# A change to a kernel

A Trainium2 kernel in Tile for eight cores. Each change is traced through the code before it is run; then its result is given, and at the end why.

## The inputs

From the reference program:

~~~python
D_MODEL = 2048
BATCH = 1
SEQ = 256
DEPTH = 1
CONV_CH = D_MODEL // 2
CONV_K = 31
HEAD_DIM = 128
HEADS_PER_GROUP = 4
DILATED_GROUPS = ((128, 1), (512, 4), (2048, 16))
N_GROUPS = len(DILATED_GROUPS)
N_ATTN_HEADS = HEADS_PER_GROUP * N_GROUPS
ATTN_WIDTH = N_ATTN_HEADS * HEAD_DIM
ATTN_OUT_WIDTH = HEADS_PER_GROUP * HEAD_DIM
BAND_BLOCK = 128
OFF_Q = 2 * CONV_CH
OFF_K = OFF_Q + ATTN_WIDTH
OFF_V = OFF_K + ATTN_WIDTH
OFF_G = OFF_V + ATTN_WIDTH
IN_COLS = OFF_G + 2 * D_MODEL
PEER_HEADS = 8
PEER_NKEYS = 128
PEER_EXPERTS = PEER_NKEYS * PEER_NKEYS
PEER_TOPK = 16
PEER_QDIM = 256
PEER_HALF = PEER_QDIM // 2
PEER_CHUNK = 128
EPS = 1e-6
kernel_name = "hybrid_conv_dilatedattn_peer_adaln"
_drawn_inputs = setup_float32
def setup_float32(seed: int = 0) -> dict:
    key = jax.random.key(0)
    ks = jax.random.split(key, 24)
    D, L = D_MODEL, DEPTH
    nrm = lambda k, shape, s: jax.random.normal(k, shape, jnp.float32) * s
    return {
        "x": nrm(ks[0], (BATCH, SEQ, D), 1.0),
        "c": nrm(ks[1], (BATCH, D), 1.0),
        "norm1_g": 1.0 + nrm(ks[2], (L, D), 0.02),
        "norm2_g": 1.0 + nrm(ks[3], (L, D), 0.02),
        "w_ada": nrm(ks[4], (L, D, 6 * D), 0.5 * D ** -0.5),
        "b_ada": nrm(ks[5], (L, 6 * D), 0.01),
        "w_in": nrm(ks[6], (L, D, IN_COLS), D ** -0.5),
        "conv_dw": nrm(ks[7], (L, CONV_K, CONV_CH), CONV_K ** -0.5),
        "conv_db": nrm(ks[8], (L, CONV_CH), 0.01),
        "conv_ln_g": 1.0 + nrm(ks[9], (L, CONV_CH), 0.02),
        "conv_ln_b": nrm(ks[10], (L, CONV_CH), 0.01),
        "w_conv_out": nrm(ks[11], (L, CONV_CH, D), CONV_CH ** -0.5),
        "b_conv_out": nrm(ks[12], (L, D), 0.01),
        "q_norm_g": 1.0 + nrm(ks[13], (L, N_ATTN_HEADS, HEAD_DIM), 0.02),
        "k_norm_g": 1.0 + nrm(ks[14], (L, N_ATTN_HEADS, HEAD_DIM), 0.02),
        "w_attn_o": nrm(ks[15], (L, ATTN_OUT_WIDTH, D), ATTN_OUT_WIDTH ** -0.5),
        "w_out": nrm(ks[16], (L, D, D), D ** -0.5),
        "peer_w_q": nrm(ks[17], (L, D, PEER_HEADS * PEER_QDIM), D ** -0.5),
        "peer_sub_keys": nrm(ks[18], (L, PEER_HEADS, 2, PEER_NKEYS, PEER_HALF), PEER_HALF ** -0.5),
        "peer_w_up": nrm(ks[19], (L, PEER_EXPERTS, D), D ** -0.5),
        "peer_w_down": nrm(ks[20], (L, PEER_EXPERTS, D), PEER_HEADS ** -0.5),
    }
def setup_float32(seed=0):
    import zlib
    import numpy as np
    out = dict(_drawn_inputs(seed))
    spreads = {}
    factors = {'norm1_g': 8.0,
     'norm2_g': 22.509,
     'b_ada': 6.273,
     'conv_db': 35.296,
     'conv_ln_g': 25.219,
     'conv_ln_b': 52.955,
     'b_conv_out': 37.258,
     'q_norm_g': 8.0,
     'k_norm_g': 8.0}
    for name, (base, spread) in spreads.items():
        noise = np.random.default_rng([zlib.crc32(name.encode()), seed]).standard_normal(out[name].shape)
        drawn = base * np.exp(spread * noise) if base else spread * noise
        out[name] = __import__('jax').numpy.asarray(drawn.astype(out[name].dtype))
    for name, factor in factors.items():
        out[name] = (out[name] * factor).astype(out[name].dtype)
    return out
def setup_inputs():
    return {k: jnp.asarray(v).astype(jnp.bfloat16) for k, v in setup_float32(0).items()}
~~~

## The kernel

This version passes the check below. Parts that the changes do not touch are left out, as marked.

~~~python
import contextlib
import concourse.bass as bass
from concourse import mybir
from concourse.masks import make_identity
G8 = [list(range(8))]
E8 = ("core_a", "core_b", "hbm")
F32 = mybir.dt.float32
F16 = mybir.dt.float16
BF = mybir.dt.bfloat16
I32 = mybir.dt.int32
U32 = mybir.dt.uint32
A = mybir.ActivationFunctionType
O = mybir.AluOpType
AX = mybir.AxisListType
EPS = 1e-6
DEPTH = 4
# ... lines 17 to 33 left out
def exchange(tc, items):
    with tc.collective(replica_groups=G8, shared_outs=[it[0] for it in items], sems=len(items)) as cc:
        incs = []
        for sem, (o, i, kind, pat) in zip(cc.sems, items):
            incs.append(cc.remote_dma_broadcast_einops(o, i, remote_sem=sem, **{kind: pat}))
# ... lines 39 to 44 left out
def _body(tc, ins, outs):
    nc = tc.nc
    V, S, P, T = nc.vector, nc.scalar, nc.gpsimd, nc.tensor
    flight, holds = [], []
    def behind(i, other, why):
        tc.add_manual_dep(i.ins, other.ins.name, mybir.DependencyInfo(mybir.DependencyClass.Sync, mybir.DependencyReason.DATA), reason=why)
    depth = [DEPTH]
    def load(out, in_):
        i = nc.sync.dma_start(out=out, in_=in_)
        if len(flight) >= depth[0]:
            behind(i, flight[-depth[0]], "load depth")
        while holds:
            behind(i, holds.pop(), "exchange first")
        flight.append(i)
    def rsqrt(o, x_, tmp, n):
        V.tensor_single_scalar(tmp[:, 0:n].bitcast(I32), x_.bitcast(I32), 1, op=O.arith_shift_right)
        V.tensor_scalar(o.bitcast(I32), tmp[:, 0:n].bitcast(I32), -1.0, 1597463007.0, op0=O.mult, op1=O.add)
        for _ in range(2):
            V.tensor_tensor(tmp[:, 0:n], o, o, op=O.mult)
            V.scalar_tensor_tensor(tmp[:, 0:n], tmp[:, 0:n], -0.5, x_, op0=O.mult, op1=O.mult)
            V.scalar_tensor_tensor(o, tmp[:, 0:n], 1.5, o, op0=O.add, op1=O.mult)
    out = outs[0]
    with contextlib.ExitStack() as es:
        cst = es.enter_context(tc.sbuf_pool(name="cst", bufs=1))
        big = es.enter_context(tc.sbuf_pool(name="big", bufs=1))
        upp = es.enter_context(tc.sbuf_pool(name="upp", bufs=1))
        act = es.enter_context(tc.sbuf_pool(name="act", bufs=1))
        sm = es.enter_context(tc.sbuf_pool(name="sm", bufs=1))
        ps = es.enter_context(tc.psum_pool(name="ps", bufs=1))
        K = 1024
        def pa(name, bufs=4):
            return ps.tile([128, 512], F32, name=name, tag="a", bufs=bufs)
        def ptr(name, dt=F16):
            return ps.tile([128, 1024], dt, name=name, tag="t", bufs=2)
        def pss(name, shape=(128, 512), dt=F32):
            return ps.tile(list(shape), dt, name=name, tag="s", bufs=2)
        xv = ins["x"][0].rearrange("(a p) d -> p a d", p=128)
        x = act.tile([128, 2, 2048], BF, name="x", offset=0)
        cT = cst.tile([128, 16], BF, name="cT")
        nc.scalar.dma_start(out=cT[:], in_=ins["c"][0].rearrange("(p j) -> p j", p=128))
        for a_ in range(2):
            nc.scalar.dma_start(out=x[:, a_, :], in_=xv[:, a_, :])
        wada = ins["w_ada"][0].rearrange("(p j) n -> p j n", p=128)
        ada = [upp.tile([128, 16, 256], BF, name=f"ada{c}", offset=c * 8 * K) for c in range(5)]
# ... lines 89 to 94 left out
        vecA = cst.tile([16, 128], BF, name="vecA")
        sdma(out=vecA[:], in_=ins["norm1_g"][0].rearrange("(j p) -> j p", p=128))
        bad = cst.tile([6, 256], BF, name="bad")
        sdma(out=bad[:], in_=ins["b_ada"][0].rearrange("(ch f) -> ch f", ch=6)[:, bass.ds(pid * 256, 256)])
        load_ada(1)
        vecB = cst.tile([34, 128], BF, name="vecB")
# ... lines 101 to 111 left out
        wg = big.tile([128, 2, 16, 128], BF, name="wg", offset=0)
        wqk = big.tile([128, 16, 512], BF, name="wqk", offset=8 * K)
        wv = big.tile([128, 16, 256], BF, name="wv", offset=24 * K)
        wgt = big.tile([128, 2, 16, 256], BF, name="wgt", offset=32 * K)
# ... lines 116 to 120 left out
        vecC = cst.tile([8, 128], BF, name="vecC")
        sdma(out=vecC[0:2, :], in_=ins["norm2_g"][0].rearrange("(j p) -> j p", p=128))
        sdma(out=vecC[2:4, :], in_=ins["b_conv_out"][0].rearrange("(j p) -> j p", p=128))
        sdma(out=vecC[4:6, :], in_=ins["q_norm_g"][0, bass.ds(unit * 2, 2), :])
        sdma(out=vecC[6:8, :], in_=ins["k_norm_g"][0, bass.ds(unit * 2, 2), :])
        skey = sm.tile([128, 2, 128], BF, name="skey")
# ... lines 127 to 130 left out
        wao = big.tile([128, 4, 256], BF, name="wao", offset=60 * K)
        load(wao[:], ins["w_attn_o"][0].rearrange("(r p) n -> p r n", p=128))
        wco = big.tile([128, 8, 256], BF, name="wco", offset=56 * K)
        for h in range(2):
            load(wco[:, h * 4:h * 4 + 4], ins["w_conv_out"][0].rearrange("(r p) n -> p r n", p=128)[:, h * 4:h * 4 + 4])
        xo = sm.tile([128, 2, 256], BF, name="xo")
        sdma(out=xo[:], in_=xv[:, :, bass.ds(pid * 256, 256)])
# ... lines 138 to 140 left out
        id32 = cst.tile([128, 128], F32, name="id32")
        make_identity(nc, id32[:])
        iota = cst.tile([128, 128], F16, name="iota")
# ... lines 144 to 146 left out
        id16 = cst.tile([128, 128], F16, name="id16")
        V.tensor_copy(id16[:], id32[:])
        idb = cst.tile([128, 128], BF, name="idb")
        V.tensor_copy(idb[:], id32[:])
        ones = cst.tile([128, 128], F32, name="ones")
        V.memset(ones[:], 1.0)
        wrm = cst.tile([128, 512], BF, name="wrm")
        V.memset(wrm[:], 0.5)
        def warm(n, pool=pa):
            pw = pool("pw")
            for _ in range(n):
                T.matmul(pw[:], idb[:], wrm[:], start=True, stop=True)
# ... lines 159 to 161 left out
        S.activation(th[:], cT[:], A.Tanh, scale=0.5)
        sc_ = sm.tile([128, 16], F32, name="sc_")
        V.scalar_tensor_tensor(sc_[:], th[:], 1.0, cT[:], op0=O.add, op1=O.mult)
        sil = cst.tile([128, 16, 2], F16, name="sil")
# ... lines 166 to 170 left out
        for a_ in range(2):
            S.activation(xsc[:, 0, :], x[:, a_, 0:1024], A.Square, accum_out=xss[:, 0, a_:a_ + 1])
            V.scalar_tensor_tensor(xsc[:, 1, :], x[:, a_, 1024:2048], 1.0, x[:, a_, 1024:2048], op0=O.mult, op1=O.mult,
                                   accum_out=xss[:, 1, a_:a_ + 1])
# ... lines 175 to 177 left out
        V.tensor_tensor(xs1[:], xss[:, 0, :], xss[:, 1, :], op=O.add)
        V.tensor_scalar(xs1[:], xs1[:], 1.0 / 2048, EPS, op0=O.mult, op1=O.add)
        rsqrt(xr[:], xs1[:], rtmp, 2)
        for a_ in range(2):
            V.tensor_scalar(xn[:, a_, :], x[:, a_, :], xr[:, a_:a_ + 1], None, op0=O.mult)
        mod = cst.tile([128, 6, 2], F32, name="mod")
        vTA = cst.tile([128, 28], F32, name="vTA")
        g1 = vTA[:, 0:16]
        badas = []
        def vectors():
            vpa = ptr("vpa", BF)
            T.transpose(vpa[:, 0:16], vecA[:], idb[0:16, 0:16])
            for ct in range(2):
                T.transpose(vpa[:, 64 + 6 * ct:70 + 6 * ct], bad[:, ct * 128:(ct + 1) * 128], idb[0:6, 0:6])
            S.copy(vTA[:, 0:16], vpa[:, 0:16])
            S.copy(vTA[:, 16:28], vpa[:, 64:76])
            badas.append(vTA[:, 16:28].rearrange("p (ct ch) -> p ch ct", ct=2))
        def gemv(chs, name, between=None, then=lambda: None):
            n = len(chs)
            gp = pss(name)
# ... lines 198 to 209 left out
            V.tensor_tensor(mv, mv, gv[:, :, 1], op=O.add)
            V.tensor_tensor(mod[:, c0:c0 + n, :], mod[:, c0:c0 + n, :], bada[:, c0:c0 + n, :], op=O.add)
        gemv([0, 1], "gp1", then=vectors)
        vps = ptr("vps", BF)
        T.transpose(vps[:, 0:34], vecB[:], idb[0:34, 0:34])
        vT = cst.tile([128, 42], F32, name="vT")
        V.tensor_copy(vT[:, 0:34], vps[:, 0:34])
        lnh = cst.tile([128, 2], F32, name="lnh")
        V.tensor_scalar(lnh[:], vT[:, 32:34], 0.5, None, op0=O.mult)
        dg = upp.tile([128, 31, 128], BF, name="dg", offset=48 * K)
        def taps(k0, k1):
            for k in range(k0, k1):
                V.tensor_scalar(dg[:, k, :], idb[:], vT[:, k:k + 1], 0.5, op0=O.mult, op1=O.mult)
        taps(0, 12)
        xT = []
        for q in range(4):
            pt = ps.tile([128, 4, 256], F16, name=f"xT{q}", tag="a", bufs=4)
            for j in range(4):
                for a_ in range(2):
                    T.transpose(pt[:, j, a_ * 128:(a_ + 1) * 128], xn[:, a_, (q * 4 + j) * 128:(q * 4 + j + 1) * 128], id16[:])
            xT.append(pt)
# ... lines 231 to 233 left out
        V.scalar_tensor_tensor(a1[:].rearrange("p (r c) -> p r c", r=8), m1r[:, :, 2:4], 1.0,
                               g1.rearrange("p (r c) -> p r c", r=8), op0=O.add, op1=O.mult)
        korder = [0, 4, 1, 5, 2, 6, 3, 7, 8, 12, 9, 13, 10, 14, 11, 15]
        hT = act.tile([128, 16, 256], F16, name="hT", offset=16 * K)
        for j in korder:
            src = xT[j // 4][:, j % 4, :]
            sh = m1r[:, j // 2, j % 2:j % 2 + 1]
            if j // 4 % 2 == 0:
                V.tensor_scalar(hT[:, j, :], src, a1[:, j:j + 1], sh, op0=O.mult, op1=O.add)
            else:
                S.activation(hT[:, j, :], src, A.Identity, scale=a1[:, j:j + 1], bias=sh)
        qss = sm.tile([128, 2, 4], F32, name="qss")
        qn = upp.tile([128, 2, 512], F16, name="qn", offset=56 * K)
# ... lines 247 to 252 stand in the diff
                T.matmul(pg[:, i * 256:(i + 1) * 256], wg[:, i, k, :], hT[:, k, :], start=(n == 0), stop=(n == 15))
        tg = sm.tile([128, 256], F32, name="tg")
        S.activation(tg[:], pg[:, 256:512], A.Tanh, scale=0.5)
        taps(12, 20)
        V.scalar_tensor_tensor(u[:, 30:286], tg[:], 1.0, pg[:, 0:256], op0=O.add, op1=O.mult)
        taps(20, 31)
        pqk = [pa("pqk0"), None]
        def qk(a_, n0, n1):
            for n in range(n0, n1):
                k = korder_q[n]
                T.matmul(pqk[a_][:], hT[:, k, a_ * 128:(a_ + 1) * 128], wqk[:, k, :], start=(n == 0), stop=(n == 15))
        def qksq(a_):
            for i in range(4):
                S.activation(sq_[:, i % 2, :], pqk[a_][:, i * 128:(i + 1) * 128], A.Square, accum_out=qss[:, a_, i:i + 1])
        def qnorm(a_):
            V.tensor_scalar(qss[:, a_, :], qss[:, a_, :], 1.0 / 128, EPS, op0=O.mult, op1=O.add)
            rsqrt(qr[:, a_, :], qss[:, a_, :], rtmp, 4)
            for c in range(4):
                o_, i_, r_ = qn[:, a_, c * 128:(c + 1) * 128], pqk[a_][:, c * 128:(c + 1) * 128], qr[:, a_, c:c + 1]
                if a_ == 0:
                    V.tensor_scalar(o_, i_, r_, None, op0=O.mult)
                else:
                    S.activation(o_, i_, A.Identity, scale=r_)
        korder_q = list(range(16))
        qk(0, 0, 4)
        pc = pa("pc")
        for k in range(31):
            T.matmul(pc[:, 0:256], dg[:, k, :], u[:, k:k + 256], start=(k == 0), stop=(k == 30))
# ... lines 281 to 287 stand in the diff
        for g, m in ((1, 3), (2, 15)):
            V.tensor_single_scalar(dtmp[:], dist[:], m, op=O.bitwise_and)
            V.tensor_scalar(msk[:, g, :], dtmp[:], 0.0, None, op0=O.is_equal)
        V.tensor_scalar(msk[:, 0, :], dist[:], 128.0, None, op0=O.is_le)
        for g in range(3):
            V.scalar_tensor_tensor(msk[:, g, :], dist[:], 0.0, msk[:, g, :], op0=O.is_ge, op1=O.mult)
# ... lines 294 to 301 stand in the diff
        exchange(tc, [(str_[:], cst_s[:], "repeat", "R p f -> S (R p) f")])
        pqk[1] = pa("pqk1")
        qk(1, 0, 8)
        qnorm(0)
        pls = pss("pls")
        for a_ in range(2):
            for t_ in range(2):
# ... lines 309 to 319 stand in the diff
            for i in range(4):
                T.transpose(pt[:, i * 128:(i + 1) * 128], qn[:, a_, i * 128:(i + 1) * 128], id16[:])
            sl = slice(a_ * 128, (a_ + 1) * 128)
            for i in range(2):
                S.activation(qkT[:, i, sl], pt[:, i * 128:(i + 1) * 128], A.Identity, scale=qkg[:, i:i + 1])
            S.copy(qkT[:, 2:4, sl], pt[:, 256:512].rearrange("p (i t) -> p i t", i=2))
        qkturn(0)
        qksq(1)
        st = sm.tile([128, 2, 2], F32, name="st")
        V.tensor_scalar(st[:].rearrange("p a b -> p (a b)"), pls[:, 0:4], 1.0 / 1024, None, op0=O.mult)
        m2 = sm.tile([128, 2], F32, name="m2")
        V.tensor_tensor(m2[:], st[:, :, 0], st[:, :, 0], op=O.mult)
        V.tensor_tensor(m2[:], st[:, :, 1], m2[:], op=O.subtract)
        V.tensor_scalar(m2[:], m2[:], 0.0, EPS, op0=O.max, op1=O.add)
# ... lines 334 to 339 left out
        pr = upp.tile([128, 4, 256], F16, name="pr", offset=58 * K)
        prT = upp.tile([128, 4, 256], F16, name="prT", offset=60 * K)
# ... lines 342 to 344 left out
        def vproj(a_, k0=0, k1=16):
            if k0 == 0:
                pv[a_] = pa(f"pv{a_}")
            for k in range(k0, k1):
                T.matmul(pv[a_][:, 0:256], hT[:, k, a_ * 128:(a_ + 1) * 128], wv[:, k, :], start=(k == 0), stop=(k == 15))
            if k1 == 16:
                S.copy(vv[:, a_, :], pv[a_][:, 0:256])
        def score(ix):
            a_, j = ix // 2, ix % 2
            w = 128 * (a_ + 1)
            p_ = pss(f"psc{ix}")
            T.matmul(p_[:, 0:w], qkT[:, j, a_ * 128:(a_ + 1) * 128], qkT[:, 2 + j, 0:w], start=True, stop=True)
            V.tensor_tensor(sb_[:, ix, 0:w], p_[:, 0:w], bias[:, a_, 0:w], op=O.add)
            V.reduce_max(md[a_][:, 2 * j:2 * j + 1], sb_[:, ix, 0:w], axis=AX.X)
            V.tensor_scalar(nm[:, ix:ix + 1], md[a_][:, 2 * j:2 * j + 1], -1.0, None, op0=O.mult)
            S.activation(pr[:, ix, 0:w], sb_[:, ix, 0:w], A.Exp, bias=nm[:, ix:ix + 1], accum_out=md[a_][:, 2 * j + 1:2 * j + 2])
# ... lines 361 to 363 left out
        def probT(ix):
            a_ = ix // 2
            pt = ptr(f"ptp{ix}")
            for kk in range(a_ + 1):
                T.transpose(pt[:, kk * 128:(kk + 1) * 128], pr[:, ix, kk * 128:(kk + 1) * 128], id16[:])
            S.copy(prT[:, ix, 0:(a_ + 1) * 128], pt[:, 0:(a_ + 1) * 128])
        def attnv(a_):
            po[a_] = pa(f"po{a_}")
            for j in range(2):
                for kk in range(a_ + 1):
                    T.matmul(po[a_][:, j * 128:(j + 1) * 128], prT[:, a_ * 2 + j, kk * 128:(kk + 1) * 128], vv[:, kk, j * 128:(j + 1) * 128],
                             start=(kk == 0), stop=(kk == a_))
        exs, fos = [], []
        def merge(a_):
            m6 = mdr[a_][:, 0:6, :].rearrange("p (g b) (j t) -> p t g b j", b=2, t=2)
            M = sm.tile([128, 2, 2], F32, name=f"M{a_}")
            V.reduce_max(M[:], m6[:, 0].rearrange("p g b j -> p b j g"), axis=AX.X)
# ... lines 381 to 386 stand in the diff
            V.reduce_sum(zz[:], zs[:].rearrange("p g b j -> p b j g"), axis=AX.X)
            V.reciprocal(zz[:], zz[:])
            fo = sm.tile([128, 2], F32, name=f"fo{a_}")
            V.tensor_tensor(fo[:], ex[:].rearrange("p g b j -> p (g b) j")[:, bass.ds(unit, 1), :].rearrange("p a j -> p (a j)"),
                            zz[:, bass.ds(par, 1), :].rearrange("p a j -> p (a j)"), op=O.mult)
            of = sm.tile([128, 2, 128], F16, name=f"of{a_}")
            for j in range(2):
                V.tensor_scalar(of[:, j, :], po[a_][:, j * 128:(j + 1) * 128], fo[:, j:j + 1], None, op0=O.mult)
            return of
        orr = [None, None]
        def send_o(a_, of):
            pot = ptr(f"pot{a_}")
            for j in range(2):
                T.transpose(pot[:, j * 128:(j + 1) * 128], of[:, j, :], id16[:])
            oT = sm.tile([128, 256], F16, name=f"oT{a_}")
            S.copy(oT[:], pot[:, 0:256])
            orr[a_] = act.tile([128, 8, 256], F16, name=f"orr{a_}", offset=(8 + 4 * a_) * K)
            exchange(tc, [(orr[a_][:], oT[:], "repeat", "R p f -> S p R f")])
        pgt = [None, None]
        tgt = [None, None]
        def gate(a_, i, cts=(0, 1)):
            if i == 0 and 0 in cts:
                pgt[a_] = pa(f"pgt{a_}")
            for ct in cts:
                c = i * 2 + ct
                for k in range(16):
                    T.matmul(pgt[a_][:, c * 128:(c + 1) * 128], wgt[:, i, k, ct * 128:(ct + 1) * 128], hT[:, k, a_ * 128:(a_ + 1) * 128],
                             start=(k == 0), stop=(k == 15))
            if i == 1 and 1 in cts:
                tgt[a_] = act.tile([128, 512], F32, name=f"tgt{a_}", offset=(24 + 2 * a_) * K)
                S.activation(tgt[a_][:], pgt[a_][:], A.Tanh, scale=0.5)
        vproj(0, 0, 8)
# ... lines 419 to 426 stand in the diff
        ln1 = big.tile([128, 256], F32, name="ln1", offset=6 * K)
        V.tensor_tensor(ln1[:], cv[:, 0, :], plb[:, 0:256], op=O.mult)
        V.tensor_tensor(ln1[:], ln1[:], plb[:, 256:512], op=O.subtract)
        V.tensor_scalar(ln1[:], ln1[:], lnh[:, 0:1], lnh[:, 1:2], op0=O.mult, op1=O.add)
        ln2 = big.tile([128, 256], F32, name="ln2", offset=7 * K)
        S.activation(ln2[:], ln1[:], A.Tanh)
        uf = sm.tile([128, 256], F16, name="uf")
# ... lines 434 to 460 stand in the diff
        raw = []
        def load_up(q):
            off = (8, 16, 24, 32, 40, 0, 56, 48)[q] * K
            if q in PEQ:
                t = big.tile([128, 2, 2048], BF, name=f"upr{q}", offset=off)
                raw.append(t)
                for i in range(2):
                    for h in range(2):
                        e = q * 2 + i
                        load(t[:, i, h * 1024:(h + 1) * 1024], ins["peer_w_up"][0, e * 128:(e + 1) * 128, h * 1024:(h + 1) * 1024])
                return
            t = big.tile([128, 8, 512], BF, name=f"upr{q}", offset=off)
            raw.append(t)
            for b in range(4):
                load(t[b * 32:(b + 1) * 32], ins["peer_w_up"][0, q * 256:(q + 1) * 256, b * 512:(b + 1) * 512].rearrange("(g e) f -> e g f", g=8))
        upT = []
        PEQ = (3,)
        def up_turn():
            e = len(upT)
            if e // 2 in PEQ:
                t = upp.tile([128, 16, 128], BF, name=f"upT{e}", offset=e * 4 * K)
                for h in range(2):
                    pt = ptr(f"ptu{e}_{h}", BF)
                    for k in range(8):
                        T.transpose(pt[:, k * 128:(k + 1) * 128], raw[e // 2][:, e % 2, h * 8 + k:2048:16], idb[:])
                    S.copy(t[:, h * 8:h * 8 + 8, :].rearrange("p a b -> p (a b)"), pt[:])
                upT.append([t[:, k, :] for k in range(16)])
                return
            t = upp.tile([128, 8, 4, 32], I32, name=f"upT{e}", offset=e * 4 * K)
            src = raw[e // 2][:, (e % 2) * 4:(e % 2) * 4 + 4, :].rearrange("p g f -> p (g f)").bitcast(I32)
            V.transpose(t[:].rearrange("p c g e -> p g c e"), src.rearrange("p (g i c) -> p g c i", g=4, i=32))
            v = t[:].rearrange("p c g e -> p (c g e)").bitcast(BF).rearrange("p (c n s) -> p c s n", c=8, s=2)
            upT.append([v[:, k // 2, k % 2, :] for k in range(16)])
        mr = [None, None]
        pyc = [None, None]
        def conv_out(a_):
            pyc[a_] = pa(f"pyc{a_}")
            for ct in range(2):
                for r in range(8):
                    T.matmul(pyc[a_][:, ct * 128:(ct + 1) * 128], wco[:, r, ct * 128:(ct + 1) * 128], ur[:, r, a_ * 128:(a_ + 1) * 128],
                             start=(r == 0), stop=(r == 7))
        yc = [act.tile([128, 256], F32, name=f"yc{a_}", offset=(4 + a_) * K) for a_ in range(2)]
        ya = [act.tile([128, 256], F32, name=f"ya{a_}", offset=(6 + a_) * K) for a_ in range(2)]
        def conv_gate(a_):
# ... lines 505 to 520 stand in the diff
            mr[a_] = act.tile([128, 8, 256], F16, name=f"mr{a_}", offset=(16 + 4 * a_) * K)
# ... lines 522 to 534 stand in the diff
        modr = sm.tile([128, 2, 256], F32, name="modr")
        v2 = sm.tile([128, 2, 2], F32, name="v2")
        V.scalar_tensor_tensor(v2[:, 1], mod[:, 4, :], 1.0, vT[:, 34:36], op0=O.add, op1=O.mult)
        V.tensor_scalar(v2[:, 0], mod[:, 2, :], 0.5, None, op0=O.mult)
# ... lines 539 to 545 stand in the diff
                for l in range(2):
                    T.matmul(pmb[:, (i * 2 + ct) * 128:(i * 2 + ct + 1) * 128], vh[:, l, i, ct:ct + 1].to_broadcast([128, 128]), id16[:],
                             start=(l == 0), stop=(l == 1))
        S.copy(modr[:].rearrange("p a b -> p (a b)"), pmb[:])
        psh = pss("psh")
        for ct in range(2):
            T.matmul(psh[0:1, ct * 128:(ct + 1) * 128], mod[:, 3, ct:ct + 1], id32[:], start=True, stop=True)
        shr = sm.tile([1, 256], F32, name="shr")
        S.copy(shr[:], psh[0:1, 0:256])
# ... lines 555 to 562 stand in the diff
        def project(a_):
# ... lines 564 to 597 stand in the diff
            T.transpose(skp[:, a_ * 128:(a_ + 1) * 128], skey[:, a_, :], idb[:])
        S.copy(skT[:].rearrange("p a b -> p (a b)"), skp[:, 0:256])
        warm(4)
        h2 = act.tile([128, 16, 260], F16, name="h2", offset=24 * K)
        V.memset(h2[:, :, 129:130], 0.0)
        def norm2(a_):
            r2 = sm.tile([128, 2], F32, name=f"r2{a_}")
            V.reduce_sum(r2[:, 1:2], ssr[a_][:], axis=AX.X)
            V.tensor_scalar(r2[:, 1:2], r2[:, 1:2], 1.0 / 2048, EPS, op0=O.mult, op1=O.add)
            rsqrt(r2[:, 0:1], r2[:, 1:2], rtmp, 1)
            pnb = pss(f"pnb{a_}")
            T.matmul(pnb[:, 0:128], r2[:, 0:1].to_broadcast([128, 128]), id32[:], start=True, stop=True)
            rs = sm.tile([128, 128], F16, name=f"rs{a_}")
            V.tensor_copy(rs[:], pnb[:, 0:128])
            V.tensor_tensor(h2[:, :, 130 * a_:130 * a_ + 128], xr2[a_][:], rs[:].unsqueeze(1).to_broadcast([128, 16, 128]), op=O.mult)
            if a_ == 0:
                V.tensor_copy(h2[:, :, 128], sh2r[:])
# ... lines 615 to 619 left out
        def query(a_):
            if a_ == 0:
                pq.extend([pa("pq0"), pa("pq1")])
            for i in range(2):
                for k in range(16):
                    T.matmul(pq[i][:, span[a_]], wq[:, k, i * 128:(i + 1) * 128], h2[:, k, span[a_]], start=(k == 0), stop=(k == 15))
                if a_ == 0:
                    S.copy(qb[:, i:i + 1], pq[i][:, 128:129])
                S.activation(qT[:, i, a_ * 128:(a_ + 1) * 128], pq[i][:, 130 * a_:130 * a_ + 128], A.Identity, bias=qb[:, i:i + 1])
        def keyscore(a_):
            psc = pss(f"pscore{a_}")
            for i in range(2):
                T.matmul(psc[:, i * 128:(i + 1) * 128], qT[:, i, a_ * 128:(a_ + 1) * 128], skT[:, i, :], start=True, stop=True)
            S.copy(sc[:, a_ * 2:a_ * 2 + 2, :].rearrange("p a b -> p (a b)"), psc[:, 0:256])
        ga = act.tile([128, 16, 256], F16, name="ga", offset=16 * K)
        ub = sm.tile([128, 16], F32, name="ub")
        def up_half(e, a_):
            p_ = pa(f"pu{e}_{a_}")
            for k in range(16):
                T.matmul(p_[:, span[a_]], upT[e][k], h2[:, k, span[a_]], start=(k == 0), stop=(k == 15))
            if a_ == 0:
                S.copy(ub[:, e:e + 1], p_[:, 128:129])
            S.activation(ga[:, e, a_ * 128:(a_ + 1) * 128], p_[:, 130 * a_:130 * a_ + 128], A.Gelu, bias=ub[:, e:e + 1])
        def up(e):
            p_ = pa(f"pu{e}")
            for k in range(16):
                T.matmul(p_[:, 0:258], upT[e][k], h2[:, k, 0:258], start=(k == 0), stop=(k == 15))
# ... lines 647 to 663 stand in the diff
            up_turn()
        x1h = sm.tile([128, 2, 256], F16, name="x1h")
        x1l = sm.tile([128, 2, 256], F16, name="x1l")
        up_half(0, 1)
        up_half(1, 1)
        ada.append(sm.tile([128, 16, 256], BF, name="ada5", tag="wq"))
        load_ada(5)
        sct = sm.tile([128, 2, 128], F32, name="sct")
        tv = sm.tile([128, 4, 16], F32, name="tv")
        ti = sm.tile([128, 4, 16], U32, name="ti")
        for h in range(2):
            two = (2 * h, 2 * h + 1)
            for ix in two:
# ... lines 677 to 684 left out
        up_turn()
        up(2)
        up_turn()
# ... lines 688 to 695 left out
        for a_ in range(2):
            V.tensor_tensor(cand[:, a_], tv[:, a_ * 2, :].unsqueeze(2).to_broadcast([128, 16, 16]),
                            tv[:, a_ * 2 + 1, :].unsqueeze(1).to_broadcast([128, 16, 16]), op=O.add)
        cf = [cand[:, a_].rearrange("p a b -> p (a b)") for a_ in range(2)]
        for a_ in range(2):
            V.max(top[:, a_, 0:8], cf[a_])
        for a_ in range(2):
            V.match_replace(out=cdt[:, a_], in_to_replace=top[:, a_, 0:8], in_values=cf[a_], imm_value=-3e38)
        for a_ in range(2):
# ... lines 705 to 709 left out
        S.activation(ee[:], ee[:], A.Tanh, scale=0.5)
        for a_ in range(2):
# ... lines 712 to 726 left out
        V.tensor_scalar(e2[:], ee[:], -1.0, 1.0, op0=O.mult, op1=O.add)
        V.reciprocal(e2[:], e2[:])
        V.scalar_tensor_tensor(ee[:], ee[:], 1.0, e2[:], op0=O.add, op1=O.mult)
# ... lines 730 to 740 left out
        pl = ptr("pl")
        for i in range(3):
            for a_ in range(2):
                T.transpose(pl[0:16, i * 256 + a_ * 128:i * 256 + (a_ + 1) * 128], pk[:, i, a_, :], id16[:])
# ... lines 745 to 747 left out
        up_turn()
        up(7)
        up_turn()
        up_turn()
        lrf = sm.tile([128, 3, 32], F32, name="lrf")
        V.tensor_copy(lrf[:], lr[:])
        oh1 = upp.tile([128, 32, 128], F16, name="oh1", offset=0)
        oh2 = upp.tile([128, 32, 128], F16, name="oh2", offset=8 * K)
        gs = upp.tile([128, 2, 8, 16, 16], F16, name="gs", offset=16 * K)
        gr = upp.tile([128, 2, 8, 16, 16], F16, name="gr", offset=24 * K)
        osq = sm.tile([128, 2, 4, 128], F16, name="osq")
        def onehots(q):
            for t in range(q * 4, q * 4 + 4):
                V.tensor_scalar(oh1[:, t, :], iota[:], lrf[:, 0, t:t + 1], lrf[:, 2, t:t + 1], op0=O.is_equal, op1=O.mult)
                if q in (0, 1, 2, 7):
                    S.activation(osq[:, q % 2, t % 4, :], iota[:], A.Square, scale=-1.0, bias=lrf[:, 1, t:t + 1])
                else:
                    (P if q in (3, 4, 5, 6) else V).tensor_scalar(oh2[:, t, :], iota[:], lrf[:, 1, t:t + 1], None, op0=O.is_equal)
            if q in (0, 1, 2, 7):
                S.activation(oh2[:, q * 4:q * 4 + 4, :].rearrange("p a b -> p (a b)"), osq[:, q % 2].rearrange("p a b -> p (a b)"),
                             A.Relu, scale=-1.0, bias=ones[:, 0:1])
        qorder = (0, 1, 3, 2, 4, 7, 5, 6)
        def outer(n):
            q = qorder[n]
            p_ = pss(f"pG{q}")
# ... lines 773 to 775 left out
            S.copy(dst, p_[:].rearrange("p (t n) -> p t n", t=4))
        def half(u):
            exchange(tc, [(gr[:, u].rearrange("p s n t -> p s (n t)"), gs[:, u].rearrange("p s n t -> p s (n t)"), "rearrange", "R P S F -> S P R F")])
        def weigh(u, e0, e1):
            v = ga[:, e0:e1, :].rearrange("p e (r u t) -> p u e r t", r=8, u=2)[:, u]
            V.tensor_tensor(v, v, gr[:, u, :, e0:e1, :].rearrange("p r e t -> p e r t"), op=O.mult)
# ... lines 782 to 785 left out
        up_turn()
        onehots(3)
        up(10)
        up_turn()
        onehots(2)
        up_turn()
# ... lines 792 to 795 left out
        up_turn()
# ... lines 797 to 800 left out
        up_turn()
# ... lines 802 to 811 left out
        for q in range(8):
            t = big.tile([128, 2, 2048], BF, name=f"wd{q}", offset=(8, 16, 24, 32, 40, 0, 56, 48)[q] * K)
            for i in range(2):
# ... lines 815 to 817 left out
                wd.append(t[:, i, :])
# ... lines 819 to 823 left out
        for c, (t0, n) in enumerate(chunks):
            o_ = (0, 4, 6)[c]
            sp.append(upp.tile([128, 2, 8, n], F16, name=f"sp{c}", offset=(32 + o_) * K))
            rp.append(upp.tile([128, 2, 8, n], F16, name=f"rp{c}", offset=(40 + o_) * K))
            fr.append(upp.tile([n, 8, 256], BF, name=f"fr{c}", offset=(48 + 4 * c) * K))
# ... lines 829 to 831 left out
        for c, (t0, n) in enumerate(chunks):
            o_ = (0, 64, 96)[c]
            S.copy(idp[:, o_:o_ + n // 2].rearrange("p (r j) -> p r j", r=4), cols(c, id16[:]))
        pf = {}
        def begin(c):
            t0, n = chunks[c]
            pf[c] = pss(f"pf{c}")
# ... lines 839 to 841 left out
        def finish(c):
# ... lines 843 to 846 left out
            fs = sm.tile([n, 256], BF, name=f"fs{c}")
# ... lines 848 to 850 left out
        def evac(k, o_, i_):
            if k % 2:
                V.tensor_copy(o_, i_)
            else:
                S.copy(o_, i_)
        pd = [pa(f"pd0_{s}") for s in range(4)]
        for e in range(16):
# ... lines 858 to 867 left out
            if e == 7:
# ... lines 869 to 872 left out
                for ct in range(2):
                    S.activation(idg[:, ct, :], id32[:], A.Identity, scale=mod[:, 5, ct:ct + 1])
                S.copy(x1h[:], x1[:])
                V.tensor_tensor(x1l[:], x1[:], x1h[:], op=O.subtract)
# ... lines 877 to 902 left out
~~~

## The check

Each version is built for the chip and then run in the instruction-level simulator with its race detector on. The run must end, and the outputs must be finite and agree with the reference within bounds. A version can fail by a data race, a semaphore race, a deadlock, NaN or inf, wrong values, a read of memory that it has not written, or a refusal by the build. The simulator fills memory that was never written with NaN and refuses most reads of bytes that still belong to an earlier tile. Tile gives a tile its slot at its first write; tiles of one tag take their slots in the order in which the code first writes them, while other ready work may be reordered; a deadlock over slots is found when the kernel is built. The race detector takes semaphore waits and drains, with what follows from them, as order. Queue order serves between TensorE's matmuls and transposes, except in the row-tile case below; on another engine it does not order a compute instruction's write after an earlier compute instruction's read, whatever the distance. It also counts as data races, when nothing orders them, two engines on one PSUM bank and 32-partition quadrant, reads included; two matmuls from different row tiles of one tiling mode into one bank and quadrant; and two Pool instructions in which different Q7 cores both read or both write the same 16 partitions, the cores being counted from each operand's start partition. A wait on an engine's compute instruction covers its earlier compute instructions. Most reads of SBUF or PSUM bytes last written under another tensor's name are refused, padding included.

## Change 1, to the kernel above

~~~diff
--- before.py
+++ after.py
@@ -247,6 +247,7 @@
         vv = sm.tile([128, 2, 256], F16, name="vv")
         sq_ = sm.tile([128, 2, 128], F32, name="sq_")
         qr = sm.tile([128, 2, 4], F32, name="qr")
+        warm(4, pss)
         pg = pa("pg")
         for i in range(2):
             for n, k in enumerate(korder):
@@ -281,7 +282,15 @@
         cv = big.tile([128, 2, 256], F32, name="cv", offset=0)
         S.activation(cv[:, 0, :], pc[:, 0:256], A.Identity, bias=vT[:, 31:32])
         S.activation(cv[:, 1, :], pc[:, 0:256], A.Square, bias=vT[:, 31:32])
-        qk(0, 4, 16)
+        vpc = ptr("vpc", BF)
+        T.transpose(vpc[:, 0:8], vecC[:], idb[0:8, 0:8])
+        V.tensor_copy(vT[:, 34:42], vpc[:, 0:8])
+        qkg = cst.tile([128, 2], F32, name="qkg")
+        V.scalar_tensor_tensor(qkg[:], vT[:, 38:40], 128.0 ** -0.5, vT[:, 40:42], op0=O.mult, op1=O.mult)
+        qk(0, 4, 10)
+        pst = pss("pst", (1, 512))
+        T.matmul(pst[:], ones[:, 0:1], cv[:].rearrange("p a b -> p (a b)"), start=True, stop=True)
+        qk(0, 10, 16)
         qksq(0)
         msk = act.tile([128, 3, 512], F32, name="msk", offset=26 * K)
         dtmp = act.tile([128, 512], I32, name="dtmp", offset=32 * K)
@@ -294,8 +303,6 @@
         bias = upp.tile([128, 2, 256], F32, name="bias", offset=62 * K)
         V.tensor_scalar(bias[:].rearrange("p a b -> p (a b)"), msk[:, bass.ds(grp, 1), :].rearrange("p a b -> p (a b)"),
                         1e30, -1e30, op0=O.mult, op1=O.add)
-        pst = pss("pst", (1, 512))
-        T.matmul(pst[:], ones[:, 0:1], cv[:].rearrange("p a b -> p (a b)"), start=True, stop=True)
         cst_s = big.tile([1, 512], F32, name="cst_s", offset=2 * K)
         V.tensor_copy(cst_s[:], pst[:])
         str_ = big.tile([8, 512], F32, name="str_", offset=4 * K)
@@ -309,11 +316,6 @@
                 T.matmul(pls[:, a_ * 2 + t_:a_ * 2 + t_ + 1], str_[:, t_ * 256 + a_ * 128:t_ * 256 + (a_ + 1) * 128], ones[0:8, 0:1],
                          start=True, stop=True)
         qk(1, 8, 16)
-        vpc = ptr("vpc", BF)
-        T.transpose(vpc[:, 0:8], vecC[:], idb[0:8, 0:8])
-        V.tensor_copy(vT[:, 34:42], vpc[:, 0:8])
-        qkg = cst.tile([128, 2], F32, name="qkg")
-        V.scalar_tensor_tensor(qkg[:], vT[:, 38:40], 128.0 ** -0.5, vT[:, 40:42], op0=O.mult, op1=O.mult)
         qkT = act.tile([128, 4, 256], F16, name="qkT", offset=32 * K)
         def qkturn(a_):
             pt = ptr(f"ptq{a_}")
@@ -381,6 +383,8 @@
             ex = sm.tile([128, 3, 2, 2], F32, name=f"ex{a_}")
             V.tensor_tensor(ex[:], m6[:, 0], M[:].unsqueeze(1).to_broadcast([128, 3, 2, 2]), op=O.subtract)
             S.activation(ex[:], ex[:], A.Exp)
+            return m6, ex
+        def merge_b(a_, m6, ex):
             zs = sm.tile([128, 3, 2, 2], F32, name=f"zs{a_}")
             V.tensor_tensor(zs[:], ex[:], m6[:, 1], op=O.mult)
             zz = sm.tile([128, 2, 2], F32, name=f"zz{a_}")
@@ -419,8 +423,6 @@
         score(0)
         score(1)
         send_md(0)
-        vproj(0, 8, 16)
-        qnorm(1)
         plb = pss("plb")
         for i in range(4):
             T.matmul(plb[:, i * 128:(i + 1) * 128], lnr[:, i:i + 1].to_broadcast([128, 128]), id32[:], start=True, stop=True)
@@ -434,27 +436,22 @@
         V.scalar_tensor_tensor(uf[:], ln2[:], 1.0, ln1[:], op0=O.add, op1=O.mult)
         ur = act.tile([128, 8, 256], F16, name="ur", offset=0)
         exchange(tc, [(ur[:], uf[:], "repeat", "R p f -> S p R f")])
+        vproj(0, 8, 16)
+        qnorm(1)
         gate(0, 0)
         probT(0)
         probT(1)
-        qkturn(1)
+        e0 = merge(0)
         attnv(0)
         gate(0, 1, (0,))
-        of0 = merge(0)
+        of0 = merge_b(0, *e0)
+        qkturn(1)
+        send_o(0, of0)
         score(2)
         score(3)
         send_md(1)
         gate(0, 1, (1,))
-        send_o(0, of0)
         vproj(1)
-        probT(2)
-        probT(3)
-        gate(1, 0)
-        attnv(1)
-        of1 = merge(1)
-        gate(1, 1, (0,))
-        send_o(1, of1)
-        gate(1, 1, (1,))
         wo = big.tile([128, 16, 256], BF, name="wo", offset=48 * K)
         for h in range(4):
             load(wo[:, h * 4:h * 4 + 4], ins["w_out"][0].rearrange("(k p) n -> p k n", p=128)[:, h * 4:h * 4 + 4])
@@ -505,16 +502,18 @@
             for ct in range(2):
                 S.activation(yc[a_][:, ct * 128:(ct + 1) * 128], pyc[a_][:, ct * 128:(ct + 1) * 128], A.Identity, bias=vT[:, 36 + ct:37 + ct])
             V.scalar_tensor_tensor(yc[a_][:], tgt[a_][:, 0:256], 1.0, yc[a_][:], op0=O.add, op1=O.mult)
+        osum = [None, None]
+        def attn_sum(a_):
+            osum[a_] = sm.tile([128, 2, 256], F16, name=f"osum{a_}")
+            o3 = orr[a_][:, 0:6, :].rearrange("p (g b) f -> p g b f", b=2)
+            V.tensor_tensor(osum[a_][:], o3[:, 0], o3[:, 1], op=O.add)
+            V.tensor_tensor(osum[a_][:], osum[a_][:], o3[:, 2], op=O.add)
         def attn_out(a_):
-            osum = sm.tile([128, 2, 256], F16, name=f"osum{a_}")
-            o3 = orr[a_][:, 0:6, :].rearrange("p (g b) f -> p g b f", b=2)
-            V.tensor_tensor(osum[:], o3[:, 0], o3[:, 1], op=O.add)
-            V.tensor_tensor(osum[:], osum[:], o3[:, 2], op=O.add)
             pya = pa(f"pya{a_}")
             for ct in range(2):
                 for h in range(4):
                     T.matmul(pya[:, ct * 128:(ct + 1) * 128], wao[:, h, ct * 128:(ct + 1) * 128],
-                             osum[:, h // 2, h % 2 * 128:(h % 2 + 1) * 128], start=(h == 0), stop=(h == 3))
+                             osum[a_][:, h // 2, h % 2 * 128:(h % 2 + 1) * 128], start=(h == 0), stop=(h == 3))
             V.scalar_tensor_tensor(ya[a_][:], tgt[a_][:, 256:512], 1.0, pya[:, 0:256], op0=O.add, op1=O.mult)
             mg = sm.tile([128, 256], F16, name=f"mg{a_}")
             V.tensor_tensor(mg[:], yc[a_][:], ya[a_][:], op=O.add)
@@ -522,13 +521,23 @@
             return exchange(tc, [(mr[a_][:], mg[:], "repeat", "R p f -> S p R f")])
         conv_out(0)
         conv_gate(0)
+        probT(2)
+        probT(3)
+        gate(1, 0, (0,))
+        attn_sum(0)
         arrived = attn_out(0)
         holds.append(arrived[-1])
         wq = sm.tile([128, 16, 256], BF, name="wq", tag="wq")
         for h in range(4):
             load(wq[:, h * 4:h * 4 + 4], ins["peer_w_q"][0].rearrange("(p k) n -> p k n", p=128)[:, h * 4:h * 4 + 4])
-        for q in range(3):
-            load_up(q)
+        load_up(0)
+        e1 = merge(1)
+        attnv(1)
+        gate(1, 0, (1,))
+        of1 = merge_b(1, *e1)
+        gate(1, 1, (0,))
+        send_o(1, of1)
+        gate(1, 1, (1,))
         conv_out(1)
         conv_gate(1)
         gemv([2, 3, 4], "gp2")
@@ -539,7 +548,6 @@
         vh = sm.tile([128, 2, 2, 2], F16, name="vh")
         V.tensor_copy(vh[:, 0], v2[:])
         V.tensor_tensor(vh[:, 1], v2[:], vh[:, 0], op=O.subtract)
-        attn_out(1)
         pmb = pss("pmb")
         for i in range(2):
             for ct in range(2):
@@ -555,8 +563,8 @@
         x1 = sm.tile([128, 2, 256], F32, name="x1")
         xa = sm.tile([128, 2, 256], F16, name="xa")
         ss = sm.tile([128, 2], F32, name="ss")
-        ga2 = act.tile([128, 256], F32, name="ga2", offset=28 * K)
-        xoa = act.tile([128, 2, 256], F32, name="xoa", offset=29 * K)
+        ga2 = upp.tile([128, 256], F32, name="ga2", offset=58 * K)
+        xoa = upp.tile([128, 2, 256], F32, name="xoa", offset=56 * K)
         V.tensor_tensor(ga2[:], modr[:, 0, :], modr[:, 1, :], op=O.mult)
         V.tensor_tensor(xoa[:], xo[:], modr[:, 1, :].unsqueeze(1).to_broadcast([128, 2, 256]), op=O.mult)
         ptm, xaT, ssr, xr2 = [], [], [], []
@@ -564,34 +572,47 @@
             ptm.append(pa(f"ptm{a_}"))
             for k in range(16):
                 T.matmul(ptm[a_][:, 0:256], mr[a_][:, k // 2, k % 2 * 128:(k % 2 + 1) * 128], wo[:, k, :], start=(k == 0), stop=(k == 15))
+        pxt = []
         def residual(a_):
-            xq = act.tile([128, 256], F32, name=f"xq{a_}", offset=(32 + a_) * K)
+            xq = act.tile([128, 256], F32, name=f"xq{a_}", offset=33 * K)
             V.tensor_tensor(xq[:], ptm[a_][:, 0:256], ga2[:], op=O.mult)
             V.tensor_tensor(xa[:, a_, :], xq[:], xoa[:, a_, :], op=O.add)
-            V.tensor_tensor(x1[:, a_, :], ptm[a_][:, 0:256], modr[:, 0, :], op=O.mult)
-            V.tensor_tensor(x1[:, a_, :], x1[:, a_, :], xo[:, a_, :], op=O.add)
-            x1q = act.tile([128, 256], F32, name=f"x1q{a_}", offset=31 * K)
-            S.activation(x1q[:], x1[:, a_, :], A.Square, accum_out=ss[:, a_:a_ + 1])
+        def turn(a_):
             t = [ps.tile([128, 8, 128], F16, name=f"pxt{a_}{h}", tag="ta"[a_], bufs=(2, 4)[a_]) for h in range(2)]
             for k in range(16):
                 T.transpose(t[k // 8][0:16, k % 8, :], xa[:, a_, k:256:16], id16[:])
+            pxt.append(t)
+        def square(a_):
+            V.tensor_tensor(x1[:, a_, :], ptm[a_][:, 0:256], modr[:, 0, :], op=O.mult)
+            V.tensor_tensor(x1[:, a_, :], x1[:, a_, :], xo[:, a_, :], op=O.add)
+            x1q = upp.tile([128, 256], F32, name=f"x1q{a_}", offset=59 * K)
+            S.activation(x1q[:], x1[:, a_, :], A.Square, accum_out=ss[:, a_:a_ + 1])
+        def send_x(a_):
             xaT.append(act.tile([16, 16, 128], F16, name=f"xaT{a_}", offset=(8 + 4 * a_) * K))
-            V.tensor_copy(xaT[a_][:, 0:8, :], t[0][0:16])
-            S.copy(xaT[a_][:, 8:16, :], t[1][0:16])
+            V.tensor_copy(xaT[a_][:, 0:8, :], pxt[a_][0][0:16])
+            S.copy(xaT[a_][:, 8:16, :], pxt[a_][1][0:16])
             ssr.append(sm.tile([128, 8], F32, name=f"ssr{a_}"))
             xr2.append(act.tile([128, 16, 128], F16, name=f"xr2{a_}", offset=4 * a_ * K))
             return exchange(tc, [(ssr[a_][:], ss[:, a_:a_ + 1], "repeat", "R p f -> S p (R f)"),
                                  (xr2[a_][:].rearrange("p k t -> p (k t)"), xaT[a_][:].rearrange("p k t -> p (k t)"), "repeat", "R p f -> S (R p) f")])
         project(0)
+        attn_sum(1)
+        residual(0)
+        attn_out(1)
+        turn(0)
+        square(0)
+        arrived = send_x(0)
         for k in range(16):
             T.matmul(psh[0:16, 256 + k:257 + k], shr[:, k:256:16], ones[0:1, 0:1], start=True, stop=True)
         sh16 = sm.tile([16, 16], F16, name="sh16")
         S.copy(sh16[:], psh[0:16, 256:272])
         sh2r = sm.tile([128, 16], F16, name="sh2r")
         exchange(tc, [(sh2r[:], sh16[:], "repeat", "R p f -> S (R p) f")])
-        residual(0)
-        project(1)
-        arrived = residual(1)
+        holds.append(arrived[-1])
+        depth[0] = 2
+        load_up(1)
+        load_up(2)
+        up_turn()
         skT = cst.tile([128, 2, 128], BF, name="skT")
         skp = ptr("skp", BF)
         for a_ in range(2):
@@ -647,17 +668,22 @@
             S.copy(ub[:, e:e + 1], p_[:, 128:129])
             S.activation(ga[:, e, :].rearrange("p (a t) -> p a t", a=2), p_[:, 0:260].rearrange("p (a t) -> p a t", a=2)[:, :, 0:128], A.Gelu,
                          bias=ub[:, e:e + 1])
+        project(1)
+        norm2(0)
+        residual(1)
+        query(0)
+        turn(1)
+        square(1)
+        arrived = send_x(1)
         holds.append(arrived[-1])
+        depth[0] = DEPTH
         for q in range(3, 8):
             load_up(q)
         up_turn()
-        norm2(0)
-        up_turn()
-        query(0)
         keyscore(0)
         up_half(0, 0)
+        norm2(1)
         up_half(1, 0)
-        norm2(1)
         query(1)
         keyscore(1)
         for _ in range(4):
~~~

### Trace

1. Hunks in order.
- `warm(4, pss)`: one more "s" PSUM tile.
- `vpc`/`qkg` and `pst` move up, between pieces of `qk(0, ...)` (tags "t", "s").
- `merge` splits into `merge` and `merge_b`.
- `vproj(0, 8, 16)`, `qnorm(1)` move behind the `ur` exchange; `qkturn(1)` behind `merge_b(0)`; `send_o(0)` before `score(2)`.
- `probT(2)`, `probT(3)`, `gate(1, ...)`, `attnv(1)`, `merge(1)`, `send_o(1)` move behind the `wo` loads and interleave with `conv_out(0)` and `attn_out(0)`.
- `osum` becomes a list written by `attn_sum`.
- `load_up(1)`, `load_up(2)` move behind `send_x(0)`, with depth 2.
- `ga2`, `xoa`, `x1q` move from `act` to `upp` 56K-60K; `xq` goes to `act` 33K.
- `residual` splits into `residual`, `turn`, `square`, `send_x`; `project(1)`, `norm2(0)`, `query(0)` interleave with the second half.

2. Early PSUM moves. `pool("pw")` calls `pss("pw")`, giving [128,512] F32, one bank; four matmuls with `start=True` write it and nobody reads it, so it is released after them. Order in "s": gp1, pw, pst, pls, psc0, psc1, plb, psc2, psc3, gp2, pmb, psh. None of the first eleven needs a later "s" tile for its readers. `pst` reads `cv`, both halves of which the two `S.activation` lines write first. It lands in another bank than `pqk[0]`, so its `start=True` leaves the open qk group's bits alone: the Trainium skill's PSUM page limits the clearing to one bank.

3. `vpc`: `vecC[:]` rows 0:8 are all filled by four `sdma` calls. `vT[:, 34:42]` is written before `qkg` reads 38:42, and before the later readers of 34:38. Closed.

4. `merge_b` uses `m6`, `ex`, `po[a_]`, `unit`, `par`; the first two arrive as `*e0`/`*e1`. `M` is not needed there. `attnv(0)` writes `po[0]` before `merge_b(0)`, and `attnv(1)` before `merge_b(1)`. `score(2)` needs `qkT[:, :, 128:256]`; `qkturn(1)` stands before it and `qnorm(1)` before that. `vproj(0, 8, 16)` ends with the copy into `vv[:, 0]`, before `attnv(0)`; `vproj(1)` precedes `attnv(1)`.

5. Tag "a", four slots. First writes: pqk1, pv0, pgt0, po0, pv1, pyc0, pgt1, pya0, po1, pyc1, ptm0, pya1. With pqk1, pv0, pgt0, po0 open, pv1 takes the place of pqk1 or pv0, both finished by then. pyc0 and pgt1 come after the last readers of po0 and pgt0. While pgt1 stays open until the tanh, pya0, po1, pyc1 fit in the other three places. ptm0 takes a place released by pyc0 or pya0. Their readers do not need ptm0.

6. Does `mr0` overlap something still needed? `mr[0]` is 8*256*2 = 4096 B at `act` 16K; `hT` is 16*256*2 = 8192 B at 16K-24K. `attn_out(0)` now stands before `gate(1, 0, (1,))` and both halves of `gate(1, 1, ...)`, which read `hT`. So the exchange into `mr0` must wait for matmuls that stand later in the code. The slot is given at first write and other ready work may pass. Is there a cycle? Those gate matmuls need `wgt`, `hT` and `pgt[1]`, whose slot was taken by `gate(1, 0, (0,))` before. Nothing in them needs `mr0`.

7. The neighbours of that wait. `attnv(1)` needs `prT` and `vv`; `merge(1)` needs `mdr[1]`, sent by `send_md(1)` before. The `wq` loads wait on `arrived[-1]`, and `load_up(0)` queues behind them; no gate matmul waits on either. Even with each engine in code order, TensorE reaches `gate(1, 1, (1,))` without `mr0`: the transposes of `send_o(1)` need `of1`, which needs no later exchange. If exchanges keep their order, `send_o(1)` waits for `mr0`, but the gate does not wait for `orr1`. The first matmul that reads `mr0` is `project(0)`, after all gates. The wait costs time but makes no cycle. All cores run the same order. Lines 39 to 44 of the exchange are left out, so its ready handling is not examined.

8. `upp` moves. `xoa` is 2048 B at 56K-58K over `qn`, last read by `qkturn(1)`. `ga2` is 1024 B at 58K and `x1q` 1024 B at 59K, both over `pr` (58K-60K), last read by `probT(3)`. All new writers follow. The later tenant is `upT14` at 56K; only upT0 and upT1 are made before `square(1)` and `residual(1)` are done. Closed.

9. `act` around `h2`: 16*260*2 = 8320 B at 24K, ending at 32896. `tgt1` (26K-28K) is last read in `attn_out(1)`, before the memset of `h2`. `xq` at 33K = 33792 lies clear of it, which matters because `residual(1)` now runs beside a live `h2`. `xr2[0]` at 0-4K replaces `ur`, last read by `conv_out(1)`; `xr2[1]` at 4K-8K replaces yc/ya, last read in `attn_out(1)`. `xaT` 0 and 1 replace `orr` 0 and 1 after `attn_sum`. `ga` at 16K is first written in `up_half(0, 0)`, after `project(1)` read `mr1`.

10. Late "a" tags: ptm1, pq0, pq1, pxt10, pxt11. pq0 and pq1 stay open until `query(1)`, so pxt11 needs ptm1's slot. ptm1's last reader is `square(1)`, after `turn(1)` in the code. Does it need pxt11? `V.tensor_tensor(x1[:, a_, :], ptm[a_][:, 0:256], modr[:, 0, :], op=O.mult)` needs only ptm1 and `modr`, so it can run and release the slot. Then `send_x(1)` releases both pxt tiles for pu0_0 and pu1_0, and `query(1)` gets `xr2[1]`. No cycle.

11. `psh` stays open over `turn(0)` and `send_x(0)`, which use "t" only; `pnb0` comes after its last read. `sh2r` is exchanged before `norm2(0)` copies it.

12. Loads. `load_up(1)`, `load_up(2)` go to `big` 16K and 24K, over finished `wqk` and `wv`. `load_up(7)` at 48K overwrites `wo` after `project(1)`; `load_up(6)` at 56K overwrites `wco`/`wao` after `attn_out(1)`. `flight[-2]` and then `flight[-4]` exist. The hold on `send_x(0)` needs `mr0` and `wo` only, neither of which stands behind the held loads. `upT` has two entries at `up_half(1, 0)`, from two `up_turn()` calls; both use `raw[0]`.

13. Weighing: no missing writer and no wrong value was found. The riskiest access is the write of `mr0` over a live `hT`, whose remaining readers need only `pgt[1]`, already placed by `gate(1, 0, (0,))`; next is pxt11 waiting for ptm1. Both resolve if ready work may pass a stalled first write. The forecast is a pass, with a slot deadlock at build as the main alternative.

Verdict before the run: it passes the check (chance of passing: 72 in 100).

### Result

The version passed the check.

## Why change 1 passed

A near version deadlocked:

~~~text
concourse.bass_interp.DeadlockException: Deadlock detected!
Tile h2_1284 (needed by I-1285, InstMemset from kernel.py::623) is waiting for a slot of tag 'offset=24576 bytes=8320 bufs=1 align_bytes=32' of pool 'act' (bufs=1); live tiles on the bytes of that tag's free slots: ga2_1162, xoa_1163.
If tiles on the same bytes must be live at the same time, give one of them other bytes, for example with offset= or a larger ring window.
Core 0, ins I-1309, InstTensorReduce from kernel.py::626 deadlocked waiting for instruction I-1285, InstMemset from kernel.py::623 to start in instruction I-1309
[cut]
~~~

From that version to this one:

~~~diff
--- before.py
+++ after.py
@@ -564,6 +564,6 @@
         xa = sm.tile([128, 2, 256], F16, name="xa")
         ss = sm.tile([128, 2], F32, name="ss")
-        ga2 = act.tile([128, 256], F32, name="ga2", offset=28 * K)
-        xoa = act.tile([128, 2, 256], F32, name="xoa", offset=29 * K)
+        ga2 = upp.tile([128, 256], F32, name="ga2", offset=58 * K)
+        xoa = upp.tile([128, 2, 256], F32, name="xoa", offset=56 * K)
         V.tensor_tensor(ga2[:], modr[:, 0, :], modr[:, 1, :], op=O.mult)
         V.tensor_tensor(xoa[:], xo[:], modr[:, 1, :].unsqueeze(1).to_broadcast([128, 2, 256]), op=O.mult)
@@ -575,5 +575,5 @@
         pxt = []
         def residual(a_):
-            xq = act.tile([128, 256], F32, name=f"xq{a_}", offset=(32 + a_) * K)
+            xq = act.tile([128, 256], F32, name=f"xq{a_}", offset=33 * K)
             V.tensor_tensor(xq[:], ptm[a_][:, 0:256], ga2[:], op=O.mult)
             V.tensor_tensor(xa[:, a_, :], xq[:], xoa[:, a_, :], op=O.add)
@@ -586,5 +586,5 @@
             V.tensor_tensor(x1[:, a_, :], ptm[a_][:, 0:256], modr[:, 0, :], op=O.mult)
             V.tensor_tensor(x1[:, a_, :], x1[:, a_, :], xo[:, a_, :], op=O.add)
-            x1q = act.tile([128, 256], F32, name=f"x1q{a_}", offset=31 * K)
+            x1q = upp.tile([128, 256], F32, name=f"x1q{a_}", offset=59 * K)
             S.activation(x1q[:], x1[:, a_, :], A.Square, accum_out=ss[:, a_:a_ + 1])
         def send_x(a_):
~~~

The easiest place to break is the life of `h2` in `act`. It starts at 24K = 24576 and takes 8320 bytes, so it ends at 32896. Change 1 puts `norm2(0)`, whose writes follow `V.memset(h2[:, :, 129:130], 0.0)`, before `residual(1)` and `square(1)`. `residual(1)` still reads `ga2` and `xoa`.

In the near version these lay in `act` at 28K to 29K and 29K to 31K, inside the bytes of `h2`. The message names the pair: `h2_1284`, needed by the memset I-1285, waits for `ga2_1162` and `xoa_1163`. I-1309, an InstTensorReduce at line 626, is the `V.reduce_sum` of `norm2`, three lines below the memset at 623; it waits for that memset to start. `residual(1)`, the last reader of both tiles, comes after it on the Vector engine. That closes the cycle; this last link is read from the code.

`ga2 = upp.tile([128, 256], F32, name="ga2", offset=58 * K)` and `xoa` at 56K take them off those bytes. There they replace `pr` and `qn`, whose last readers, `probT(3)` and `qkturn(1)`, stand earlier.

`x1q1` at 31K would also have lain inside a live `h2`, while `norm2(1)` needs what `square(1)` feeds; likely a second cycle, not run. The move to `upp` 59K removes it.

The rule, from the check's text and the message: a tile cannot take its slot while live tiles hold its bytes.

On a chip. No chip run of this version is shown, and a pass in the simulator leaves that open.

The trace in hindsight. The forecast was right, but the deciding overlap was only half examined. Step 8 checked the new `upp` homes and step 9 the extent of `h2`, 24576 + 8320 = 32896; neither asked what `ga2`, `xoa` and `x1q` would have done inside it.

Step 8 is false in "only upT0 and upT1 are made before `square(1)`": the printed code has one `up_turn()` before it, so only upT0. The closing stands.

Step 12 is too narrow in "needs `mr0` and `wo` only": `residual(0)` and `square(0)`, which feed `send_x(0)`, also read `ga2`, `xoa`, `modr` and `xo`. All four are written by lines before the held loads, so its conclusion stands.

Step 13 ranks "the write of `mr0` over a live `hT`" riskiest; the near run stopped at `h2`. Its condition that ready work may pass is not needed: step 7 shows this with engines in code order, and in step 10 the stalled transposes stand on TensorE while the last reader of ptm1 stands on the Vector engine. Step 7 left the exchange's ready handling open, in left-out lines; the pass settles that doubt for the simulator, and the slot deadlock feared in step 13 for the build.

To carry over. When a reordering moves a tile's first write ahead of the last reads of other tiles, list every tile with a fixed offset inside its byte range and check that none of the readers left behind needs that write or stands, on its engine, behind it or behind work that waits for it.
